# A change to a kernel

A Trainium2 kernel in raw Bass. Each change is traced through the code before it is run; then its result is given, and at the end why.

## The inputs

From the reference program:

~~~python
D_MODEL = 1024
BATCH = 1
SEQ = 1024
DEPTH = 2
DEC_BATCH = 1
DEC_SEQ = 64
PAST_LEN = 2048
CHUNK = 64
N_EVEN = (DEPTH + 1) // 2
N_ODD = DEPTH // 2
PLE_DIM = 256
D_A = D_MODEL // 2
CONV_W = 3
H_F = 8
HD_F = 64
D_F = H_F * HD_F
D_MIX = D_A + D_F
IN_COLS = 3 * D_A + 3 * D_F + H_F
IN_SPLITS = (D_A, 2 * D_A, 3 * D_A, 3 * D_A + D_F, 3 * D_A + 2 * D_F, 3 * D_A + 3 * D_F)
QBLK = 128
HD_R = 64
H_R = D_MODEL // HD_R
LORA_W = 64
LORA_A = 64
LORA_G = 128
D_FF = -(-8 * D_MODEL // (3 * 256)) * 256
NORM_EPS = 1e-6
GN_EPS = 64e-5
L2_EPS = 1e-12
NEG_INF = -1e30
RWKV_NAMES = ('r_mu', 'r_w_r', 'r_w_k', 'r_w_v', 'r_w_o', 'r_w0', 'r_w1', 'r_w2', 'r_a0', 'r_a1', 'r_a2',
              'r_g1', 'r_g2', 'r_k_k', 'r_k_a', 'r_r_k', 'r_ln_w', 'r_ln_b')
kernel_name = 'hybrid_conv_fox_rwkv7_stream_step'
~~~

The reference program's inputs, by name, type and shape:

~~~text
x_prompt: float32 [1, 1024, 1024]
x_sample: float32 [1, 64, 1024]
p_prompt: float32 [2, 1, 1024, 256]
p_sample: float32 [2, 1, 64, 256]
cache_k: float32 [1, 1, 2048, 8, 64]
cache_v: float32 [1, 1, 2048, 8, 64]
cache_logf: float32 [1, 1, 2048, 8]
state_conv: float32 [1, 1, 2, 512]
state_shift: float32 [1, 1, 1024]
state_wkv: float32 [1, 1, 16, 64, 64]
mix_norm_pre: float32 [2, 1024]
mix_norm_post: float32 [2, 1024]
ffn_norm_pre: float32 [2, 1024]
ffn_norm_post: float32 [2, 1024]
e_w_in: float32 [1, 1024, 3080]
e_b_f: float32 [1, 8]
e_conv_w: float32 [1, 3, 512]
e_w_out: float32 [1, 1024, 1024]
r_mu: float32 [1, 6, 1024]
r_w_r: float32 [1, 1024, 1024]
r_w_k: float32 [1, 1024, 1024]
r_w_v: float32 [1, 1024, 1024]
r_w_o: float32 [1, 1024, 1024]
r_w0: float32 [1, 1024]
r_w1: float32 [1, 1024, 64]
r_w2: float32 [1, 64, 1024]
r_a0: float32 [1, 1024]
r_a1: float32 [1, 1024, 64]
r_a2: float32 [1, 64, 1024]
r_g1: float32 [1, 1024, 128]
r_g2: float32 [1, 128, 1024]
r_k_k: float32 [1, 1024]
r_k_a: float32 [1, 1024]
r_r_k: float32 [1, 16, 64]
r_ln_w: float32 [1, 1024]
r_ln_b: float32 [1, 1024]
f_w_gate: float32 [2, 1024, 2816]
f_w_up: float32 [2, 1024, 2816]
f_w_down: float32 [2, 2816, 1024]
ple_norm: float32 [2, 1024]
ple_gate: float32 [2, 1024, 1024]
ple_proj: float32 [2, 256, 1024]
~~~

## The kernel

This version passes the check below. Parts that the changes do not touch are left out, as marked.

~~~python
from contextlib import ExitStack, contextmanager
import numpy as np
import concourse.bass as bass
from concourse import mybir
F32 = mybir.dt.float32
F32R = mybir.dt.float32r
BF16 = mybir.dt.bfloat16
U8 = mybir.dt.uint8
ALU = mybir.AluOpType
ACT = mybir.ActivationFunctionType
AX_X = mybir.AxisListType.X
P = 128
D = 1024
KT = D // P
# ... lines 15 to 18 left out
T = S0 + DEC
NCH = 3
CH = T // NCH
# ... lines 22 to 32 left out
C = 64
# ... lines 34 to 39 left out
SLOTS = 4
SLOT = HALF * P
WCOLS = KT * P
# ... lines 43 to 53 left out
MIXER = 2 * NF + 4 * KT + 2 * KT
CHUNKS = [3 * 8 + 5, 3 * 8 + 5 + MIXER + 6 + 4 * KT]
# ... lines 56 to 64 left out
NL = len(LEVELS) - 1
class Tally:
    def __init__(self, engine):
        self.engine, self.n, self.per, self.i = engine, {}, {}, None
    def val(self, name, off=0):
        base = self.n.get(name, 0) + off
        if self.per.get(name):
            return self.i * self.per[name] + base
        return base
    def some(self, name, off=0):
        return bool(self.per.get(name)) or self.n.get(name, 0) + off > 0
    def up(self, name, k=1):
        self.n[name] = self.n.get(name, 0) + k
        return self.val(name)
    @contextmanager
    def loop(self, times, **per):
        before = dict(self.n)
# ... lines 82 to 89 left out
    def unit(self):
        s = self.n.get("mm_done", 0) % 2
        return s, self.up("mm_done"), self.up(f"read{s}")
    def skip(self, units):
        for _ in range(units):
            self.unit()
    def chunk(self):
        slot = self.n.get("chunk", 0) % SLOTS
        self.up("chunk")
        return slot, self.up(f"w{slot}", 16)
    def skip_chunks(self, chunks):
        for _ in range(chunks):
            self.chunk()
def build_trunk(nc, I, O, stop=99):
    ctx = ExitStack()
    with ctx:
        def sb(name, shape, dt=F32):
            return ctx.enter_context(nc.sbuf_tensor(name, shape, dt))
        def sem(name):
            return ctx.enter_context(nc.semaphore(name))
        def scratch(name, shape):
            return nc.dram_tensor(name, shape, F32, kind="Internal").ap()
        with ExitStack() as rounded:
            Hr, Ar, Br, Wr, TMr, DWr = (rounded.enter_context(nc.sbuf_tensor(n, shape, F32R)) for n, shape in (
# ... lines 114 to 117 left out
        B = sb("B", [P, NF, T])
        W = sb("W", [P, SLOTS, WCOLS])
# ... lines 120 to 134 left out
        ps = ctx.enter_context(nc.psum_tensor("ps", [P, 8, 512], F32))
        Af = A[:, :, :].rearrange("p a n -> p (a n)")
        Bf = B[:, :, :].rearrange("p a n -> p (a n)")
        Tf = TM[:, :, :].rearrange("p a n -> p (a n)")
        Brf = Br[:, :, :].rearrange("p a n -> p (a n)")
        UPPER = {"first": (Br[:, NF - 1, 0:KT * P], TMr[:, 3, 0:KT * P]),
# ... lines 141 to 146 stand in the diff
            m = t.n.get("wh", 0)
            t.up("wh")
            return UPPER[t.stage][m % 2]
        def enter(t, stage):
            t.stage, t.n["wh"] = stage, 0
        WV = KT * DA
        wv, wvl, wvh = Bf[:, 8 * T:8 * T + WV], Brf[:, 8 * T:8 * T + WV], Brf[:, 12 * T:12 * T + WV]
        Hf = H[:, :, :].rearrange("p a n -> p (a n)")
# ... lines 155 to 160 stand in the diff
        EXP = [Tf[:, SEQ * j:SEQ * j + SEQ].rearrange("p (h n) -> p h n", h=2) for j in range(3)]
        EXPS = [Tf[:, SEQ * j:SEQ * j + 512].rearrange("p (a h n) -> p a h n", a=4, h=2) for j in range(3)]
        CKT = Bf[:, o_ + 32:o_ + 32 + 8 * (8 + NBLK)].rearrange("p (k h) -> p k h", h=HF)
        zcol = Bf[:, o_ + 240:o_ + 241]
        MB = [Hf[:, SEQ * f:SEQ * f + SEQ].rearrange("p (h n) -> p h n", h=2) for f in range(2)]
        MBS = [Hf[:, 512 * b:512 * b + P] for b in range(2)]
# ... lines 167 to 174 left out
        HEAD = [slice(0, C), slice(C, P)]
        Lb = [{n: B[:, 4 * u + j, :] for j, n in enumerate("rkwa")} for u in range(2)]
# ... lines 177 to 181 left out
        def part(cols):
# ... lines 183 to 189 left out
        for _ in range(2):
# ... lines 191 to 217 left out
        def c3(ap):
            return ap.rearrange("p (c n) -> p c n", c=NCH)
        def pset(s):
            return ps[:, NCH * s:NCH * s + NCH, 0:CH]
        d_cum = scratch("d_cum", [HF, SEQ])
        d_cums = scratch("d_cums", [HF, NALL])
        d_x = {n: scratch(f"d_{n}", [NPAIR, P, T]) for n in
               ("w", "a", "g", "r", "k", "sum")}
        d_h = scratch("d_h", [P, KT, T])
        d_y = scratch("d_y", [P, KT, T])
        d_bk = scratch("d_bk", [NPAIR, P, (NCHUNK + 1) * P])
        d_ar = scratch("d_ar", [NPAIR, P, (NCHUNK + 1) * P])
        d_v = scratch("d_v", [NPAIR, P, (NCHUNK + 1) * C])
        names = ["setup", "held", "x_in", "mm_done", "read0", "read1", "w_used", "wl_ready", "xh_ready", "xl_ready", "h_out", "h_in", "sq_ready", "sq_used", "rs_ready",
                 "normed", "h_ready", "pe_step", "act_step", "dve_step", "pool_step", "out_done",
# ... lines 233 to 239 stand in the diff
                 "y_out0", "y_out1", "y_in", "y_used", "mid_ready", "mid_hi", "mid_split", "o_all", "l_in", "l_out", "dve_p", "act_p", "pool_p", "gn_ready"]
        S = {n: sem(n) for n in names}
        for j in range(SLOTS):
            S[f"w{j}"] = sem(f"w{j}")
        block = ctx.enter_context(nc.Block())
        @block.sync
        def _(sp):
            t = Tally(sp)
            def chunk(src, n, rows=P):
                w = t.n.get("chunk", 0)
                slot = w % SLOTS
                t.up("chunk")
                if t.some("chunk", -3):
                    sp.wait_ge(S["w_used"], t.val("chunk", -3))
                sp.dma_start(W[0:rows, slot, 0:n], src).then_inc(S[f"w{slot}"], 16)
            for dst, src in ((cst[:, :], I["cst"]), (vec[:, :, :], I["vecs"]), (convw[:, :, :], I["convw"]),
                             (convs[:, :, :], I["convs"]), (bf[:, :], I["bf"]), (TM[:, 3, 0:len(LEVELS) * C], I["lvl"])):
                sp.dma_start(dst, src).then_inc(S["setup"], 16)
            for j in range(KT):
                sp.dma_start(H[:, j, :], I["x"][:, j, :]).then_inc(S["x_in"], 16)
            sp.dma_start(Bf[:, 8 * T:8 * T + KT * 512], I["wv"]).then_inc(S["wv_in"], 16)
            for j in range(2 * NA):
                chunk(I["wqk"][j], KT * P)
            chunk(I["wf"], KT * HF)
            for j in range(3 * NA):
                chunk(I["wconv"][j], KT * P)
            with t.loop(2, chunk=4) as i:
                for j in range(4):
                    chunk(I["wout"][bass.ds(i * 4 + j, 1)].rearrange("a p n -> (a p) n"), KT * P)
            def channel_mixer(l):
                for half in range(2):
                    with t.loop(HALF // 2, chunk=4) as i:
                        for j in range(4):
                            chunk(I["wgu"][l, bass.ds(i * 4 + (2 * HALF * half + j), 1)].rearrange("a p n -> (a p) n"), KT * P)
                    for j in range(2):
                        chunk(I["wgu"][l, 2 * HALF * (half + 1) - 2 + j], KT * P)
                    with t.loop(KT // 2, chunk=4) as i:
                        for j in range(2):
                            w2 = I["wdown"][l, bass.ds(i * 4 + (2 * j + half), 1)].rearrange("a p n -> (a p) n")
                            chunk(w2[:, 0:DOWN[0] * P], DOWN[0] * P)
                            chunk(w2[:, DOWN[0] * P:HALF * P], DOWN[1] * P)
                t.up("p_in", 16)
                sp.wait_ge(S["normed"], KT * (5 * l + 3) + 1)
                sp.dma_start(B[:, 0:NP_, :], I["p"][l]).then_inc(S["p_in"], 16)
                with t.loop(KT // 2, chunk=4) as i:
                    for j in range(2):
                        chunk(I["wpg"][l, bass.ds(i * 2 + j, 1)].rearrange("a p n -> (a p) n"), KT * P)
                        chunk(I["wpp"][l, bass.ds(i * 2 + j, 1)].rearrange("a p n -> (a p) n"), NP_ * P)
# ... lines 288 to 298 stand in the diff
                    chunk(I["wrkv"][bass.ds(i * 4 + j, 1)].rearrange("a p n -> (a p) n"), KT * P)
            with t.loop(2, chunk=4) as i:
                for j in range(4):
                    chunk(I["wo"][bass.ds(i * 4 + j, 1)].rearrange("a p n -> (a p) n"), KT * P)
            channel_mixer(1)
        @block.tensor
        def _(pe):
            t = Tally(pe)
            def first_use(ins):
                ins.then_inc(S["w_used"], 1)
            def unit(chunks, xs, cols=P, rows=P, ws=None):
                s, mm, rd = t.unit()
                pe.wait_ge(S[f"read{s}"], t.val(f"read{s}", -1))
                n, total = 0, sum(chunks)
                for count in chunks:
                    w = t.n.get("chunk", 0)
                    slot = w % SLOTS
                    t.up("chunk")
                    t.up("w_used")
                    pe.wait_ge(S[f"w{slot}"], t.up(f"w{slot}", 16))
                    for j in range(count):
                        for c in range(NCH):
                            ins = nc.tensor.matmul(
                                ps[0:cols, NCH * s + c, 0:CH], W[0:rows, slot, j * cols:(j + 1) * cols],
                                xs[n][0:rows, c * CH:(c + 1) * CH], start=(n == 0), stop=(n == total - 1))
                            if j == 0 and c == 0:
                                first_use(ins)
                        n += 1
                ins.then_inc(S["mm_done"], 1)
            def split_unit(xh, xl, cols=P, arriving=False, chunks=(KT,), mids=False):
# ... lines 329 to 331 left out
                for count in chunks:
                    slot, _ = t.chunk()
                    t.up("w_used")
                    pe.wait_ge(S["wl_ready"], t.up("wl_ready"))
                    wh, wl = wh_of(t), Wr[:, slot, 0:KT * P]
                    for j in range(count):
# ... lines 338 to 340 left out
                        if mids:
                            pe.wait_ge(S["mid_split"], t.up("mid_split"))
# ... lines 343 to 553 left out
            pe.wait_ge(S["o_read"], halves(2 * NA))
# ... lines 555 to 558 left out
            def channel_mixer():
# ... lines 560 to 565 left out
                for half in range(2):
# ... lines 567 to 577 left out
                    with t.loop(KT // 2 - 1, chunk=4, w_used=4, wl_ready=4, wh=4, mm_done=2, read0=1, read1=1,
# ... lines 579 to 581 left out
                enter(t, "mixer")
                norm()
                t.up("normed", KT)
                norm_direct()
                t.up("normed", KT)
                xh = [Br[:, NP_ + j, :] for j in range(KT)]
                for j in range(2):
                    split_unit(xh, xl, arriving=(j == 0))
                    if j == 0:
                        pe.wait_ge(S["p_in"], t.up("p_in", 16))
                    unit([NP_], [B[:, 0, :], B[:, 1, :]])
                with t.loop(KT // 2 - 1, chunk=4, w_used=4, wl_ready=2, wh=2, mm_done=4, read0=2, read1=2,
                            w0=16, w1=16, w2=16, w3=16):
                    for j in range(2):
                        split_unit(xh, xl)
                        unit([NP_], [B[:, 0, :], B[:, 1, :]])
            channel_mixer()
            if stop < 2:
                return
# ... lines 601 to 628 stand in the diff
            for n in range(2):
                t.up("xn_ready", KT)
                split_units(KT, xh, xlow[(n + 1) % 2])
            t.up("xn_ready", KT)
            enter(t, "value")
            pe.wait_ge(S["xl_ready"], t.up("xl_ready", KT))
            with t.loop(2, mm_done=12, read0=6, read1=6, key_sq=4, rk_ready=4, chunk=4, w_used=4, w0=16, w1=16, w2=16, w3=16,
                        wl_ready=4, wh=4):
                for u in range(4):
                    pe.wait_ge(S["key_sq"], t.up("key_sq"))
                    sums(k("pair"), TM[:, 1, :])
                    split_unit(xh, xlow[1])
                    pe.wait_ge(S["rk_ready"], t.up("rk_ready"))
# ... lines 642 to 644 left out
            def heads(g):
                return [(4 * g + a, a, h, slice(C * h, C * h + C)) for a in range(4) for h in range(2)]
# ... lines 647 to 649 left out
            def gram(c, g):
                if g == 0:
                    await_("z_dup")
                    pe.wait_ge(S["tok_read"], t.val("tok_read"))
                else:
                    pe.wait_ge(S["g_ready"], t.val("g_done"))
# ... lines 656 to 660 left out
                ins.then_inc(S["g_done"], 1)
                t.up("g_done")
            def turn_n(c, g):
                await_("g_ready")
                pe.wait_ge(S["n_ready"], t.val("n_done"))
                pe.wait_ge(S["oo_read"], t.val("oo_read", 1))
# ... lines 667 to 672 left out
                ins.then_inc(S["n_done"], 1)
            def token_major(c, g):
                pe.wait_ge(S["tok_read"], t.val("tok_read"))
                pe.wait_ge(S["g_ready"], t.val("g_done"))
# ... lines 677 to 682 left out
                ins.then_inc(S["tok_done"], 1)
                t.up("tok_read", 2)
            def y(c, l, g):
                await_("m_first" if l == 0 else "m_ready")
                if l == 0:
                    await_("n_ready")
                    if c:
                        await_("m_ready")
# ... lines 691 to 693 left out
                ins.then_inc(S["y_done"], 1)
            def z(l, g):
                await_("mt_ready")
                await_("y_ready")
# ... lines 698 to 700 left out
                ins.then_inc(S["z_done"], 1)
            def pu(g, a, r):
                return ps[r, PU_BANK + g, C * a:C * a + C]
            def from_state(c, g):
                await_("c_in")
# ... lines 706 to 741 left out
            def chunk(c, prepare=True):
                n = c + 1
                y(n, 0, 0)
                turn_n(n, 1)
                from_state(c, 0)
                y(n, 0, 1)
                z(0, 0)
                from_state(c, 1)
                z(0, 1)
                y(n, 1, 0)
                solve(c, 0)
                y(n, 1, 1)
                z(1, 0)
                solve(c, 1)
                token_major(n, 0)
                z(1, 1)
                y(n, 2, 0)
                outputs(c, 0)
                y(n, 2, 1)
                z(2, 0)
                to_state(c, 0)
                token_major(n, 1)
                z(2, 1)
                y(n, 3, 0)
                outputs(c, 1)
                y(n, 3, 1)
                z(3, 0)
                if prepare:
                    gram(c + 2, 0)
                z(3, 1)
                y(n, 4, 0)
                to_state(c, 1)
                y(n, 4, 1)
                z(4, 0)
                if prepare:
                    gram(c + 2, 1)
                z(4, 1)
                if prepare:
                    turn_n(c + 2, 0)
# ... lines 781 to 799 left out
            with t.loop(3, z_dup=4, g_done=8, g_ready=8, tok_read=16, n_done=8, m_first=8, m_ready=8 * NL, n_ready=8, mt_ready=8 * NL,
                        y_ready=8 * NL, c_in=8, a_ready=8, u_ready=8, oo_read=8):
# ... lines 802 to 831 left out
        def _(act):
# ... lines 833 to 904 left out
                        act.wait_ge(S["x_ready"], 2 * groups(p - 1, len(COLS) if f else FIRST_HALF[1]))
                    nc.scalar.activation(MB[f], ps[:, 0:2, :], ACT.Copy).then_inc(S["mb_read"], 1)
                else:
                    act.wait_ge(S["x_ready"], 2 * (groups(p - 1) if p > NA else groups(p - 1, FIRST_HALF[1])))
# ... lines 909 to 923 left out
                act.wait_ge(S["v_done"], groups(p, last) + 1)
# ... lines 925 to 961 left out
            def channel_mixer(l):
# ... lines 963 to 978 left out
                for half in range(2):
# ... lines 980 to 986 left out
                    if half == 0:
                        for j in range(KT):
                            s, mm, rd = t.unit()
                            act.wait_ge(S["mm_done"], mm)
                            if j < 2:
                                act.wait_ge(S["mid_split"], t.val("mid_ready"))
                            else:
                                act.wait_ge(S[f"y_out{j % 2}"], t.val(f"y_out{j % 2}"))
                            nc.scalar.activation(c3(TM[:, j % 2, :]), pset(s), ACT.Copy).then_inc(S[f"read{s}"], 1)
                            t.up(f"y_out{j % 2}", 16)
                act.wait_ge(S["mid_split"], t.val("mid_ready"))
# ... lines 998 to 1005 left out
                with t.loop(KT // 2, mm_done=4, read0=2, read1=2, h_ready=2) as i:
                    for j in range(2):
                        s, mm, rd = t.unit()
                        act.wait_ge(S["mm_done"], mm)
                        act.wait_ge(S["h_ready"], t.val("h_ready", -1))
                        nc.scalar.activation(c3(TM[:, j, :]), pset(s), ACT.Sigmoid).then_inc(S[f"read{s}"], 1)
                        t.up("h_ready")
                        t.skip(1)
            act.wait_ge(S["o_read"], halves(2 * NA))
# ... lines 1015 to 1019 left out
            act.wait_ge(S["h_ready"], t.val("h_ready"))
# ... lines 1021 to 1023 left out
            act.wait_ge(S["dve_p"], t.up("dve_p"))
            def mix(n, k0=0, k1=KT):
                for kt in range(k0, k1):
                    j = t.n.get("xn_tmp", 0) % 2
                    if t.some("xn_tmp", -1):
                        act.wait_ge(S["xn_ready"], t.val("xn_tmp", -1))
                    nc.scalar.activation(TM[:, j, :], A[:, kt, :], ACT.Copy,
                                         scale=mub[:, n, kt:kt + 1]).then_inc(S["xn_tmp"], 1)
                    t.up("xn_tmp")
            def stage_first(func, bias):
                for n in range(KT):
# ... lines 1035 to 1040 left out
                    nc.scalar.activation(c3(B[:, 18 + j, :]), pset(s), func,
                                         bias=v1(bias, n)).then_inc(S[f"read{s}"], 1)
            def stage(func=ACT.Copy, bias=None):
                with t.loop(2, mm_done=4, read0=2, read1=2, xs0=16, xs1=16, xs2=16, xs3=16) as i:
                    for j in range(4):
# ... lines 1046 to 1050 left out
                        nc.scalar.activation(c3(B[:, 18 + j, :]), pset(s), func, **kw).then_inc(S[f"read{s}"], 1)
            def staged(n, bufs):
# ... lines 1053 to 1056 left out
                t.up(f"xs{j}", 16)
                nc.scalar.activation(c3(B[:, 18 + j, :]), pset(s), ACT.Copy).then_inc(S[f"read{s}"], 1)
            def upper_mixed(b, kt):
                act.wait_ge(S["xn_ready"], t.val("xn_tmp", kt + 1 - KT))
                nc.scalar.activation(Hr[:, kt, :], B[:, 8 * b + kt, :], ACT.Copy).then_inc(S["xh_ready"], 1)
            def hidden(slot, rows, func):
# ... lines 1063 to 1079 stand in the diff
                upper_mixed(1, n)
            mix(2)
            for n in range(KT):
                staged(n, 2)
            for n in range(KT):
                upper_mixed(0, n)
            for n in range(KT):
                if n < 2:
                    mix(3, 4 * n, 4 * n + 4)
                staged(n, 2)
# ... lines 1090 to 1092 left out
            act.wait_ge(S["xn_ready"], t.val("xn_tmp"))
            with t.loop(2, l_in0=2 * 64, l_in1=2 * 64, act_p=16, dve_p=8, mm_done=12, read0=6, read1=6, key_scaled=4,
                        key_sq=4, key_max=4, key_log=4, xs0=64, xs1=64) as i:
                for u in range(4):
                    pair, key, L = i * 4 + u, key2[u % 2], Lb[u % 2]
                    act.wait_ge(S[f"l_in{u % 2}"], t.up(f"l_in{u % 2}", 64))
                    nc.scalar.activation(key, L["k"], ACT.Copy,
                                         scale=vec[:, V["kk"], bass.ds(pair, 1)]).then_inc(S["key_scaled"], 1)
                    act.wait_ge(S["key_scaled"], t.up("key_scaled"))
                    nc.scalar.activation(TM[:, 1, :], key, ACT.Square).then_inc(S["key_sq"], 1)
                    t.up("key_sq")
                    nc.scalar.activation(L["w"], L["w"], ACT.Copy, scale=-DECAY).then_inc(S["act_p"], 1)
# ... lines 1105 to 1110 left out
                    act.wait_ge(S["dve_p"], t.up("dve_p"))
                    nc.scalar.activation(expL, cumL, ACT.Exp).then_inc(S["act_p"], 1)
                    nc.scalar.activation(expnL, cumL, ACT.Exp, scale=-1.0).then_inc(S["act_p"], 1)
                    act.wait_ge(S["act_p"], t.up("act_p"))
# ... lines 1115 to 1118 left out
                    act.wait_ge(S["dve_p"], t.up("dve_p"))
                    nc.scalar.activation(L["w"], L["w"], ACT.Exp).then_inc(S["act_p"], 1)
# ... lines 1121 to 1125 left out
                    nc.scalar.activation(c3(B[:, 18 + u % 2, :]), pset(s), ACT.Copy).then_inc(S[f"read{s}"], 1)
                    s, mm, rd = t.unit()
                    act.wait_ge(S["mm_done"], mm)
                    nc.scalar.activation(c3(TM[:, 2, :]), pset(s), ACT.Copy).then_inc(S[f"read{s}"], 1)
            def half_of(bank, o):
                return ps[:, bank, o:o + 256].rearrange("p (a n) -> p a n", a=4)
            def take_y(g):
                act.wait_ge(S["y_done"], t.up("y_done"))
                nc.scalar.activation(Y[:, 4 * g:4 * g + 4, :], half_of(g, 0), ACT.Copy).then_inc(S["y_ready"], 1)
            def turned_n(c, g):
                act.wait_ge(S["n_done"], t.up("n_done"))
                nc.scalar.activation(AB[c % 2][:, 4 * g:4 * g + 4, :], half_of(OUT_BANK, 256 * g), ACT.Copy).then_inc(S["n_ready"], 1)
            def token_major(c, g):
                act.wait_ge(S["tok_done"], t.up("tok_done"))
                for h in range(2):
                    nc.scalar.activation(BKUV[c % 2][:, 4 * g:4 * g + 4, :, C * h:C * h + C],
                                         ps[:, PREP_BANK + h, :].rearrange("p (a j n) -> p a j n", a=4, j=2),
                                         ACT.Copy).then_inc(S["tok_read"], 1)
            def from_state(g):
                act.wait_ge(S["a_done"], t.up("a_done"))
                nc.scalar.activation(P1[:, 4 * g:4 * g + 4, :], half_of(PU_BANK + g, 0), ACT.Copy).then_inc(S["a_ready"], 1)
            def solved(c, g):
                act.wait_ge(S["u_done"], t.up("u_done"))
# ... lines 1149 to 1151 left out
                ins.then_inc(S["u_ready"], 1)
            def outputs(g, at):
                act.wait_ge(S["oo_done"], t.up("oo_done"))
                cols = slice(at, at + C) if isinstance(at, int) else bass.ds(at, C)
                nc.scalar.activation(A[:, 4 * g:4 * g + 4, cols], half_of(OUT_BANK, 256 * g), ACT.Copy).then_inc(S["oo_read"], 1)
            def chunk(c, at, prepare=True):
                n = c + 1
                take_y(0)
                turned_n(n, 1)
                from_state(0)
                take_y(1)
                from_state(1)
                take_y(0)
                solved(c, 0)
                take_y(1)
                solved(c, 1)
                token_major(n, 0)
                take_y(0)
                outputs(0, at)
                take_y(1)
                token_major(n, 1)
                take_y(0)
                outputs(1, at)
                take_y(1)
                take_y(0)
                take_y(1)
                if prepare:
                    turned_n(c + 2, 0)
            act.wait_ge(S["st_ready"], 1)
            act.sem_inc(S["oo_read"], 1)
# ... lines 1182 to 1224 left out
        def _(dve):
# ... lines 1226 to 1255 left out
            def split_chunk(off=0, n=KT * P):
                slot, landed = t.chunk()
# ... lines 1258 to 1262 left out
                w, wh = W[:, slot, 0:n], wh_of(t)[:, 0:n]
                step(nc.vector.tensor_copy(wh, w))
                nc.vector.tensor_tensor(Wr[:, slot, 0:n], w, wh, ALU.subtract).then_inc(S["wl_ready"], 1)
# ... lines 1266 to 1297 left out
                    nc.vector.tensor_tensor(H[:, j, :], H[:, j, :], A[:, j, :], ALU.add).then_inc(S["h_ready"], 1)
# ... lines 1299 to 1312 left out
            nc.vector.tensor_tensor(wvl, wv, wvh, ALU.subtract).then_inc(S["wv_ready"], 1)
# ... lines 1314 to 1335 left out
            nc.vector.tensor_scalar(full, full, -8.0, None, ALU.mult).then_inc(S["cum_ready"], 1)
# ... lines 1337 to 1364 left out
                nc.vector.tensor_copy(TM[:, 1, S0 - PAD:S0], convs[:, c, :]).then_inc(S["tm_free"], 1)
# ... lines 1366 to 1411 left out
                    dve.wait_ge(S["x_add"], g - groups(NA) + 1)
# ... lines 1413 to 1445 left out
            def channel_mixer(l):
# ... lines 1447 to 1452 left out
                def mid_tile(i, j, at, last=False):
# ... lines 1454 to 1463 left out
                    nc.vector.tensor_tensor(c3(TM[:, j, :]), pset(s), c3(TM[:, j, :]), ALU.mult).then_inc(S[f"read{s}"], 1)
                    dve.wait_ge(S[f"read{s}"], rd)
                    dve.sem_inc(S["mid_ready"], 1)
                    dve.wait_ge(S["mid_hi"], t.up("mid_hi"))
                    hi, lo = (Br[:, HALF * o + at, :] if i is None else
                              Br[:, bass.ds(i * 2 + (HALF * o + at), 1), :].rearrange("p a n -> p (a n)") for o in range(2))
                    nc.vector.tensor_tensor(lo, TM[:, j, :], hi, ALU.subtract).then_inc(S["mid_split"], 1)
                for half in range(2):
# ... lines 1472 to 1474 left out
                    with t.loop(HALF // 2 - 1, mm_done=4, read0=2, read1=2, chunk=4, w0=16, w1=16, w2=16, w3=16, wl_ready=4,
                                wh=4, dve_step=4, mid_hi=2) as i:
# ... lines 1477 to 1480 left out
                    for m in range(KT):
# ... lines 1482 to 1488 left out
                        if half:
                            dve.wait_ge(S["mm_done"], mm)
                            if m == 0:
                                dve.wait_ge(S["y_in"], t.up("y_in", 16 * KT))
                            nc.vector.tensor_tensor(c3(A[:, m, :]), pset(s), c3(A[:, m, :]), ALU.add).then_inc(S[f"read{s}"], 1)
# ... lines 1494 to 1500 left out
                def ple_tiles(i, last):
                    for j in range(2):
# ... lines 1503 to 1509 left out
                        nc.vector.tensor_tensor(c3(TM[:, j, :]), pset(s), c3(TM[:, j, :]), ALU.mult).then_inc(S[f"read{s}"], 1)
                        dve.wait_ge(S[f"read{s}"], rd)
                        h = H[:, KT - 2 + j, :] if last else H[:, bass.ds(i * 2 + j, 1), :].rearrange("p a n -> p (a n)")
                        nc.vector.tensor_tensor(h, h, TM[:, j, :], ALU.add).then_inc(S["h_ready"], 1)
                        t.up("h_ready")
                with t.loop(KT // 2 - 1, mm_done=4, read0=2, read1=2, h_ready=2, chunk=4, w0=16, w1=16, w2=16, w3=16,
                            wl_ready=2, wh=2, dve_step=2) as i:
# ... lines 1517 to 1522 left out
            dve.wait_ge(S["normed"], t.val("normed"))
            for g, c in enumerate((S0 - PAD - 1, T - 1)):
                ins = nc.vector.tensor_copy(last[:, g, :], A[:, :, c:c + 1].rearrange("p a n -> p (a n)"))
            ins.then_inc(S["shift_in"], 1)
            nc.vector.memset(A[:, :, P0 - 1:P0], 0.0)
# ... lines 1528 to 1534 stand in the diff
                if order >= 2 and k0 == 0:
                    dve.wait_ge(S["mm_done"], read_by[order - 2])
                for kt in range(k0, k1):
                    j = t.n.get("xn_tmp", 0) % 2
                    dve.wait_ge(S["xn_tmp"], t.up("xn_tmp"))
                    stt(B[:, 8 * (order % 2) + kt, 1:T], A[:, kt, 0:T - 1], vec[:, V["mu0"] + n, kt:kt + 1], TM[:, j, 1:T],
                        ALU.mult, ALU.add).then_inc(S["xn_ready"], 1)
                    t.up("xn_ready")
            def lower_mixed(b):
                for kt in range(KT):
                    dve.wait_ge(S["xh_ready"], t.up("xh_ready"))
                    nc.vector.tensor_tensor(Br[:, 8 * b + kt, :], B[:, 8 * b + kt, :], Hr[:, kt, :],
                                            ALU.subtract).then_inc(S["xl_ready"], 1)
                    t.up("xl_ready")
            def split_weights(done):
                slot, landed = t.chunk()
                if done:
                    dve.wait_ge(S["mm_done"], done)
                dve.wait_ge(S[f"w{slot}"], landed)
                w, wh = W[:, slot, 0:KT * P], wh_of(t)
                step(nc.vector.tensor_copy(wh, w))
# ... lines 1556 to 1570 stand in the diff
            lower_mixed(0)
            split_weights(mm0 + 27 + KT)
            dve.wait_ge(S["mm_done"], read_by[3])
            step(nc.vector.memset(B[:, 8:16, 0:1], 0.0))
            mix(5, 3, 0, 4)
            split_weights(mm0 + 27 + KT + 1)
            mix(5, 3, 4, 8)
            for m in range(KT + 3, 2 * KT):
                split_weights(mm0 + 27 + m - 1)
            enter(t, "value")
            dve.wait_ge(S["xs2"], 96)
            dve.wait_ge(S["xs3"], 96)
            lower_mixed(1)
            t.skip(43)
            dve.wait_ge(S["mm_done"], read_by[4])
# ... lines 1586 to 1593 left out
            with t.loop(2, l_in0=2 * 64, l_in1=2 * 64, act_p=16, dve_p=8, mm_done=12, read0=6, read1=6, dve_step=16,
                        key_rn=4, key_scaled=4, rk_ready=4, rn_used=4, pair_stored=4, sum_stored=4, pair_done=4,
                        chunk=4, w0=16, w1=16, w2=16, w3=16, wl_ready=4, wh=4) as i:
                for u in range(4):
                    pair, key, L = i * 4 + u, key2[u % 2], Lb[u % 2]
                    dve.wait_ge(S[f"l_in{u % 2}"], t.up(f"l_in{u % 2}", 64))
# ... lines 1600 to 1605 left out
                    stt(TM[:, 2, :], L["r"], vec[:, V["rk"], bass.ds(pair, 1)], L["k"], ALU.mult,
                        ALU.mult).then_inc(S["rk_ready"], 1)
# ... lines 1608 to 1614 left out
                    dve.wait_ge(S["act_p"], t.up("act_p"))
                    nc.vector.tensor_tensor_scan(cumL, reset, L["w"], 0.0, ALU.mult, ALU.add).then_inc(S["dve_p"], 1)
                    dve.wait_ge(S["dve_p"], t.up("dve_p"))
                    nc.vector.tensor_tensor(L["w"], cumL, L["w"], ALU.subtract).then_inc(S["dve_p"], 1)
# ... lines 1619 to 1624 left out
                    dve.wait_ge(S["act_p"], t.up("act_p"))
                    for dst, x, y in zip(chunks(ar_out, o=C), tokens(L["r"]), tokens(expL)):
                        nc.vector.tensor_tensor(dst, x, y, ALU.mult)
                    dve.wait_ge(S["act_p"], t.up("act_p"))
# ... lines 1629 to 1632 left out
                    dve.wait_ge(S["act_p"], t.up("act_p"))
# ... lines 1634 to 1649 left out
                dve.sem_inc(S["c_in"], 1)
# ... lines 1651 to 1690 left out
                nc.vector.tensor_tensor(st, half_of(PU_BANK + g, 0), st, ALU.add).then_inc(S["st_read"], 1)
# ... lines 1692 to 1694 left out
            def chunk(c, at, prepare=True):
                n, m = c + 1, c + 2
                turn_first(n, 0)
                turn_first(n, 1)
                for l in range(2):
                    take_z(n, l, 0)
                    take_z(n, l, 1)
                take_z(n, 2, 0)
                new_state(at, 0)
                take_z(n, 2, 1)
                take_z(n, 3, 0)
                if prepare:
                    first_m(m, 0)
                take_z(n, 3, 1)
                if prepare:
                    masked(m, 0, 0)
                new_state(at, 1)
                if prepare:
                    masked(m, 0, 1)
                take_z(n, 4, 0)
                if prepare:
                    first_m(m, 1)
                    masked(m, 1, 0)
                    masked(m, 1, 1)
                take_z(n, 4, 1)
# ... lines 1720 to 1764 left out
                nc.vector.tensor_tensor(out, dev, gate, ALU.mult).then_inc(S["gn_ready"], 1)
# ... lines 1766 to 1768 left out
        def _(pool):
# ... lines 1770 to 1798 left out
            pool.wait_ge(S["out_done"], t.val("out_done"))
            pool.sem_inc(S["logf_out"], 1)
            for c in range(NA):
                pool.wait_ge(S["tm_free"], t.up("tm_free"))
# ... lines 1803 to 1807 left out
            def sample_cache(i):
                pool.dma_start(CK[i], I["ck"][:, i, :]).then_inc(S[f"kv_in{i % 3}"], 16)
                pool.dma_start(CV[i], I["cv"][:, :, i * P:i * P + P]).then_inc(S[f"kv_in{i % 3}"], 16)
            for i in range(1, NA):
                pool.wait_ge(S["bias_in0"], 32 * i)
                bias(i)
            pool.dma_start(cumk, d_cums).then_inc(S["cumk_in"], 16)
            sample_cache(2)
            nc.gpsimd.memset(QN, 0.0).then_inc(S["pool_step"], 1)
# ... lines 1817 to 1819 left out
            pool.wait_ge(S["pool_step"], t.up("pool_step"))
            for h, r in enumerate(HEAD):
                ins = nc.gpsimd.tensor_copy(QN[r, :, r], B[r, 0:NA, S0:T])
            ins.then_inc(S["qn_ready"], 1)
            for i in range(2):
                pool.wait_ge(S["s_read"], pieces(2 * i + 2))
                sample_cache(i)
            pool.wait_ge(S["v_done"], groups(NA + 1))
            sample_cache(3)
            pool.wait_ge(S["v_done"], groups(2 * NA))
            pool.dma_start(H[:, :, :], I["x"]).then_inc(S["h_in"], 16)
            def lend_h(l):
                for j in range(KT):
                    pool.wait_ge(S["h_ready"], 24 * l + j + 1)
# ... lines 1834 to 1844 left out
                for j in range(KT):
                    pool.dma_start(A[:, j, :], d_y[:, j, :]).then_inc(S["y_in"], 16)
# ... lines 1847 to 1849 left out
            def finish_y():
                pool.wait_ge(S["h_ready"], 48)
                pool.sem_inc(S["held"], 1)
                store(O["y"], H[:, :, :])
                pool.wait_ge(S["out_done"], t.val("out_done"))
            lend_h(0)
            if stop < 2:
                pool.wait_ge(S["h_ready"], 24)
                pool.sem_inc(S["held"], 1)
                store(O["y"], H[:, :, :])
                pool.wait_ge(S["out_done"], t.val("out_done"))
                return
            pool.wait_ge(S["h_ready"], 24)
            pool.dma_start(d_h, H[:, :, :]).then_inc(S["hs_out"], 16)
# ... lines 1864 to 1867 left out
            def keep(name):
                with t.loop(2, mm_done=4, read0=2, read1=2, xs0=16, xs1=16, xs2=16, xs3=16) as i:
                    for j in range(4):
                        s, mm, rd = t.unit()
                        pool.wait_ge(S[f"read{s}"], rd)
                        pool.sem_inc(S["held"], 1)
# ... lines 1874 to 1881 stand in the diff
                    for j in range(2):
                        s, mm, rd = t.unit()
                        pool.wait_ge(S[f"read{s}"], rd)
                        pool.sem_inc(S["held"], 1)
                        pool.dma_start(d_x[name][bass.ds(i * 2 + j, 1)].rearrange("a p n -> (a p) n"),
                                       B[:, 18 + j, :]).then_inc(S[f"xs{j}"], 16)
# ... lines 1888 to 1891 left out
            def load_pair(i):
                for n in "rkwa":
                    pool.dma_start(Lb[i % 2][n], d_x[n][i]).then_inc(S[f"l_in{i % 2}"], 16)
# ... lines 1895 to 1898 left out
            for i in range(NPAIR):
                t.skip(1)
# ... lines 1901 to 1920 left out
            pool.wait_ge(S["st_ready"], 1)
            def load_chunk(c, at):
                for src, dst, n in ((d_bk, ZB[c % 2][:, :, 0:P], P), (d_ar, ZA[c % 4][:, :, C:C + P], P),
                                    (d_v, ZV[c % 2][:, :, C:P], C)):
                    cols = slice(at * n, at * n + n) if isinstance(at, int) else bass.ds(at * n, n)
                    pool.dma_start(dst, src.rearrange("a p n -> p a n")[:, :, cols]).then_inc(S[f"zi{c % 2}"], 16)
            def double_chunk(c):
# ... lines 1928 to 1930 left out
                nc.gpsimd.tensor_copy(ZA[c % 4][:, :, 0:C], ZA[c % 4][:, :, P:P + C]).then_inc(S["z_dup"], 1)
            def init_m(c):
                nc.gpsimd.tensor_copy(Ms[c % 2], k("ident2").rearrange("p (a n) -> p a n", a=1)
                                      .to_broadcast([P, NPAIR, C])).then_inc(S["m_init"], 1)
            def chunk(c, at, prepare=True, load=True):
                pool.wait_ge(S["u_done"], t.up("u_done", 2))
                pool.sem_inc(S["held"], 1)
                if prepare:
                    init_m(c + 2)
                pool.wait_ge(S["tok_done"], t.up("tok_done", 2))
                pool.sem_inc(S["held"], 1)
                if load:
                    load_chunk(c + 3, at + 3)
                    double_chunk(c + 3)
# ... lines 1945 to 1950 left out
            pool.wait_ge(S["tok_done"], t.up("tok_done", 2))
            load_chunk(2, 2)
            double_chunk(2)
            pool.wait_ge(S["hs_out"], 16)
            pool.dma_start(H[:, :, :], d_h).then_inc(S["hs_in"], 16)
# ... lines 1956 to 1969 left out
                    pool.sem_inc(S["state_out"], 1)
# ... lines 1971 to 1999 left out
def kernel(**inputs):
    import concourse.bacc as bacc
    from concourse.bass_utils import run_bass_kernel_spmd
    X = {n: np.asarray(a) for n, a in inputs.items()}
# ... lines 2004 to 2009 left out
    def tiles(w, cols=P):
# ... lines 2011 to 2019 left out
    rows = {"mu%d" % n: X["r_mu"][0, n] for n in range(6)}
# ... lines 2021 to 2026 left out
        rows[short] = X[name][0]
# ... lines 2028 to 2050 left out
        "lw1": tiles(X["r_w1"][0], C)[0], "lw2": X["r_w2"][0], "la1": tiles(X["r_a1"][0], C)[0], "la2": X["r_a2"][0],
# ... lines 2052 to 2059 left out
    feed, ins = {}, {}
# ... lines 2061 to 2063 left out
        ins[n] = nc.dram_tensor("in_" + n, a.shape, mybir.dt.from_np(a.dtype), kind="ExternalInput").ap()
# ... lines 2065 to 2088 left out
~~~

## The check

Each version is built for the chip and then run in the instruction-level simulator with its race detector on. The run must end, and the outputs must be finite and agree with the reference within bounds. A version can fail by a data race, a semaphore race, a deadlock, NaN or inf, wrong values, a read of memory that it has not written, or a refusal by the build. The simulator fills memory that was never written with NaN and refuses most reads of bytes that still belong to an earlier tile. The race detector takes semaphore waits and drains, with what follows from them, as order. Queue order serves between TensorE's matmuls and transposes, except in the row-tile case below; on another engine it does not order a compute instruction's write after an earlier compute instruction's read, whatever the distance. It also counts as data races, when nothing orders them, two engines on one PSUM bank and 32-partition quadrant, reads included; two matmuls from different row tiles of one tiling mode into one bank and quadrant; and two Pool instructions in which different Q7 cores both read or both write the same 16 partitions, the cores being counted from each operand's start partition. A wait on an engine's compute instruction covers its earlier compute instructions. Most reads of SBUF or PSUM bytes last written under another tensor's name are refused, padding included.

## Change 1, to the kernel above

~~~diff
--- before.py
+++ after.py
@@ -141,6 +141,7 @@
                  "out": (Br[:, 16, 0:KT * P], Br[:, 17, 0:KT * P]),
                  "mixer": (TMr[:, 2, 0:KT * P], TMr[:, 3, 0:KT * P]),
                  "down": (DWr[:, 0, :], DWr[:, 1, :]),
+                 "lora": (TMr[:, 2, 0:KT * P], TMr[:, 3, 0:KT * P]),
                  "rkv": (TMr[:, 2, 0:KT * P], TMr[:, 3, 0:KT * P]),
                  "value": (Br[:, 20, 0:KT * P], Br[:, 21, 0:KT * P])}
         def wh_of(t):
@@ -155,6 +156,8 @@
         BIAS = [Bf[:, 12 * T + SEQ * h:12 * T + SEQ * h + SEQ] if h < 2 else Af[:, SEQ * h:SEQ * h + SEQ] for h in range(HF)]
         full, cump = Bf[0:HF, 12 * T:12 * T + NALL], Bf[0:HF, 12 * T + NALL:12 * T + NALL + SEQ]
         DWf = DW[:, :, :].rearrange("p a n -> p (a n)")
+        LOW = slice(C, P)
+        TWIN = [Br[:, 17, :], DWr[:, :, :].rearrange("p a n -> p (a n)")[:, 0:T]]
         o_ = 16 * T + 9 * 512
         TOP = [[Bf[:, o_ + 16 * b + 8 * h:o_ + 16 * b + 8 * h + 8] for h in range(2)] for b in range(2)]
         QN = Af[:, HF * SEQ + 32:HF * SEQ + 32 + NA * P].rearrange("p (a n) -> p a n", a=NA)
@@ -233,7 +236,7 @@
                  "wv_in", "wv_ready", "v_ready", "tm_free", "ax_ready", "gate_ready", "p_in",
                  "cum_ready", "cum_out", "cum_in", "lf_e", "logf_out", "ckt_done", "ckt_ready", "mb_done", "mb_read", "x_add", "x_ready", "v_done", "r_log", "r_ready", "qn_ready", "sel_ready", "cumk_in", "kv_in2", "kv_in3", "turn_done", "stage_in", "staged", "s_done", "s_read", "p_ready", "e_ready",
                  "pt_done", "pt_read", "o_done", "o_read", "ot_done", "ot_read", "bias_in0", "bias_in1", "kv_in0", "kv_in1", "attn_pair",
-                 "xn_ready", "xn_tmp", "hs_out", "hs_in", "xs0", "xs1", "xs2", "xs3", "key_sq", "rk_ready", "gn_in", "dev_sq",
+                 "xn_ready", "xn_tmp", "twin_in", "hid_raw", "hid_hi", "hid_ready", "hs_out", "hs_in", "xs0", "xs1", "xs2", "xs3", "key_sq", "rk_ready", "gn_in", "dev_sq",
                  "b_out", "key_scaled", "sum_out", "pair_done", "pair_stored", "sum_stored", "rn_used", "key_max", "key_log", "key_rn", "l_in0", "l_in1", "gn_in0", "gn_in1", "mean_in", "gn_used", "shift_in", "conv_out",
                  "zi0", "zi1", "z_dup", "g_done", "g_ready", "m_init", "tok_done", "tok_read", "n_done", "n_ready", "mt_done", "mt_ready", "a_done", "a_ready", "u_done", "u_ready", "st_done", "oo_done", "oo_read", "st_read", "m_ready", "m0_ready", "y_done", "y_ready",
                  "z_done", "t_done", "m_first", "c_done", "c_ready", "c_u", "c_st", "c_in", "chunk_done", "st_ready", "state_in", "state_out", "pa_done", "pb_done",
@@ -288,11 +291,25 @@
             channel_mixer(0)
             if stop < 2:
                 return
-            chunk(I["lw1"], KT * C)
-            chunk(I["lw2"], D, C)
-            chunk(I["la1"], KT * C)
-            chunk(I["la2"], D, C)
+            def twin_columns(src):
+                slot = t.n.get("chunk", 0) % SLOTS
+                t.up("chunk")
+                sp.wait_ge(S["w_used"], t.val("chunk", -4))
+                dst = W[:, slot, 0:KT * P].rearrange("p (k h n) -> p k h n", h=2, n=C)
+                cols = src.rearrange("p (k n) -> p k n", n=C)
+                sp.dma_start(dst[:, :, 0, :], cols).then_inc(S[f"w{slot}"], 16)
+                sp.dma_start(dst[:, :, 1, :], cols).then_inc(S["twin_in"], 16)
+            def twin_rows(src):
+                slot = t.n.get("chunk", 0) % SLOTS
+                t.up("chunk")
+                sp.wait_ge(S["w_used"], t.val("chunk", -4))
+                sp.dma_start(W[0:C, slot, 0:D], src).then_inc(S[f"w{slot}"], 16)
+                sp.dma_start(W[C:P, slot, 0:D], src).then_inc(S["twin_in"], 16)
+            twin_columns(I["lw1"])
+            twin_columns(I["la1"])
             chunk(I["lg1"], KT * P)
+            twin_rows(I["lw2"])
+            twin_rows(I["la2"])
             chunk(I["lg2"], D)
             with t.loop(3 * KT // 4, chunk=4) as i:
                 for j in range(4):
@@ -601,28 +618,61 @@
             norm_direct()
             t.up("normed", KT)
             X = [[B[:, 8 * b + j, :] for j in range(KT)] for b in range(2)]
-            def lora(b, first, rows, out):
-                pe.wait_ge(S["xn_ready"], t.up("xn_ready", KT))
-                unit([KT], X[b], cols=rows)
-                s = (t.n["mm_done"] - 1) % 2
-                pe.wait_ge(S[f"read{s}"], t.val(f"read{s}"))
-                w = t.n.get("chunk", 0)
-                slot = w % SLOTS
-                t.up("chunk")
+            def lora_in(b, twin):
+                s, mm, rd = t.unit()
+                pe.wait_ge(S[f"read{s}"], t.val(f"read{s}", -1))
+                slot, landed = t.chunk()
                 t.up("w_used")
-                pe.wait_ge(S[f"w{slot}"], t.up(f"w{slot}", 16))
+                pe.wait_ge(S[f"w{slot}"], landed)
+                if twin:
+                    pe.wait_ge(S["twin_in"], 16 * twin)
+                for j in range(KT):
+                    pe.wait_ge(S["xn_ready"], t.up("xn_ready"))
+                    for c in range(NCH):
+                        ins = nc.tensor.matmul(ps[:, NCH * s + c, 0:CH], W[:, slot, j * P:(j + 1) * P],
+                                               X[b][j][:, c * CH:(c + 1) * CH], start=(j == 0), stop=(j == KT - 1))
+                        if j == 0 and c == 0:
+                            first_use(ins)
+                ins.then_inc(S["mm_done"], 1)
+            def lora_out(q):
+                slot, _ = t.chunk()
+                t.up("w_used")
+                pe.wait_ge(S["wl_ready"], t.up("wl_ready"))
+                pe.wait_ge(S["hid_ready"], q + 1)
+                wh, wl = wh_of(t), Wr[:, slot, 0:D]
+                for m in range(KT):
+                    s, mm, rd = t.unit()
+                    pe.wait_ge(S[f"read{s}"], t.val(f"read{s}", -1))
+                    for n, w in enumerate((wh, wl)):
+                        for c in range(NCH):
+                            ins = nc.tensor.matmul(ps[:, NCH * s + c, 0:CH], w[:, m * P:(m + 1) * P],
+                                                   TWIN[q][:, c * CH:(c + 1) * CH], start=(n == 0), stop=(n == 1))
+                            if m == 0 and n == 0 and c == 0:
+                                first_use(ins)
+                    ins.then_inc(S["mm_done"], 1)
+            def lora_gate(out, rd3):
+                slot, landed = t.chunk()
+                t.up("w_used")
+                pe.wait_ge(S[f"w{slot}"], landed)
+                pe.wait_ge(*rd3)
                 for m in range(KT):
                     s, mm, rd = t.unit()
                     pe.wait_ge(S[f"read{s}"], t.val(f"read{s}", -1))
                     for c in range(NCH):
-                        ins = nc.tensor.matmul(ps[:, NCH * s + c, 0:CH], W[0:rows, slot, m * P:(m + 1) * P],
-                                               out[0:rows, c * CH:(c + 1) * CH], start=True, stop=True)
+                        ins = nc.tensor.matmul(ps[:, NCH * s + c, 0:CH], W[:, slot, m * P:(m + 1) * P],
+                                               out[:, c * CH:(c + 1) * CH], start=True, stop=True)
                         if m == 0 and c == 0:
                             first_use(ins)
                     ins.then_inc(S["mm_done"], 1)
-            lora(0, 0, C, B[:, 16, :])
-            lora(1, 0, C, B[:, 17, :])
-            lora(0, 0, P, B[:, 16, :])
+            enter(t, "lora")
+            lora_in(0, 1)
+            lora_in(1, 2)
+            lora_in(0, 0)
+            s3 = (t.n["mm_done"] - 1) % 2
+            gate_hidden = (S[f"read{s3}"], t.val(f"read{s3}"))
+            lora_out(0)
+            lora_out(1)
+            lora_gate(B[:, 16, :], gate_hidden)
             xh = [Hr[:, j, :] for j in range(KT)]
             xlow = [[Br[:, 8 * b + j, :] for j in range(KT)] for b in range(2)]
             enter(t, "rkv")
@@ -1063,17 +1113,26 @@
                 s, mm, rd = t.unit()
                 act.wait_ge(S["mm_done"], mm)
                 nc.scalar.activation(c3(B[:, slot, :])[0:rows], pset(s)[0:rows], func).then_inc(S[f"read{s}"], 1)
+            def twin_hidden(q, func):
+                if q:
+                    act.wait_ge(S["hid_ready"], q)
+                s, mm, rd = t.unit()
+                act.wait_ge(S["mm_done"], mm)
+                nc.scalar.activation(c3(B[:, 16, :]), pset(s), func).then_inc(S[f"read{s}"], 1)
+                act.wait_ge(S[f"read{s}"], rd)
+                nc.scalar.activation(TWIN[q], B[:, 16, :], ACT.Copy).then_inc(S["hid_hi"], 1)
             mix(1)
-            hidden(16, C, ACT.Tanh)
             mix(4)
+            twin_hidden(0, ACT.Tanh)
+            mix(5)
+            twin_hidden(1, ACT.Copy)
+            mix(0)
+            act.wait_ge(S["hid_ready"], 2)
+            hidden(16, P, ACT.Sigmoid)
             stage_first(ACT.Sigmoid, "w0")
             for j in range(4):
                 t.up(f"xs{j}", 16)
-            hidden(17, C, ACT.Copy)
-            mix(5)
             stage(ACT.Sigmoid, bias="a0")
-            hidden(16, P, ACT.Sigmoid)
-            mix(0)
             act.wait_ge(S["hs_out"], 16)
             for n in range(KT):
                 staged(n, 4)
@@ -1528,7 +1587,7 @@
             nc.vector.tensor_copy(A[:, :, S0 - 1:S0].rearrange("p a n -> p (a n)"), vec[:, V["shift"], :]).then_inc(S["dve_p"], 1)
             dve.wait_ge(S["dve_p"], t.up("dve_p"))
             mm0 = t.n["mm_done"]
-            read_by = [mm0 + 1, mm0 + 10, mm0 + 19, mm0 + 35, mm0 + 43, mm0 + 51]
+            read_by = [mm0 + 1, mm0 + 2, mm0 + 3, mm0 + 35, mm0 + 43, mm0 + 51]
             nc.vector.memset(B[:, 0:16, 0:1], 0.0).then_inc(S["dve_step"], 1)
             dve.wait_ge(S["dve_step"], t.up("dve_step"))
             def mix(order, n, k0=0, k1=KT):
@@ -1556,15 +1615,26 @@
                 nc.vector.tensor_tensor(Wr[:, slot, 0:KT * P], w, wh, ALU.subtract).then_inc(S["wl_ready"], 1)
                 t.up("wl_ready")
             t.n["chunk"] = t.n["w0"] = t.n["w1"] = t.n["w2"] = t.n["w3"] = 0
-            t.skip_chunks(CHUNKS[1] - 4 * KT)
-            enter(t, "rkv")
+            def lower_hidden(q):
+                dve.wait_ge(S["hid_hi"], q + 1)
+                nc.vector.tensor_tensor(TWIN[q][LOW], B[LOW, 16, :], TWIN[q][LOW], ALU.subtract).then_inc(S["hid_ready"], 1)
+            t.skip_chunks(CHUNKS[1] - 4 * KT - 3)
+            enter(t, "lora")
             mix(0, 1)
             mix(1, 4)
+            dve.wait_ge(S["twin_in"], 48)
+            split_weights(0)
+            lower_hidden(0)
             mix(2, 5)
+            dve.wait_ge(S["twin_in"], 64)
+            split_weights(0)
+            lower_hidden(1)
             mix(3, 0)
-            split_weights(0)
+            t.skip_chunks(1)
+            enter(t, "rkv")
+            split_weights(mm0 + 11)
             lower_mixed(1)
-            split_weights(0)
+            split_weights(mm0 + 19)
             mix(4, 2)
             for m in range(2, KT + 1):
                 split_weights(mm0 + 27 + m - 1)
@@ -1874,8 +1944,8 @@
                         pool.dma_start(d_x[name][bass.ds(i * 4 + j, 1)].rearrange("a p n -> (a p) n"),
                                        B[:, 18 + j, :]).then_inc(S[f"xs{j}"], 16)
                         t.up(f"xs{j}", 16)
+            t.skip(3)
             for name in "wag":
-                t.skip(1)
                 keep(name)
             for name in "rk":
                 with t.loop(4, mm_done=2, read0=1, read1=1, xs0=16, xs1=16) as i:
~~~

### Trace

1. The diff, in order.
   - `UPPER["lora"]` aliases `TMr` 2 and 3.
   - `LOW` is partitions 64..127. `TWIN[0]` is `Br[:,17,:]`; `TWIN[1]` is the first T columns of flattened `DWr`.
   - New semaphores are `twin_in`, `hid_raw`, `hid_hi` and `hid_ready`.
   - Sync queue: four twin loads, each two DMAs (one on `w{slot}`, one on `twin_in`), order lw1, la1, lg1, lw2, la2, lg2, with wait `t.val("chunk", -4)`.
   - TensorE: `lora_in` three times, `lora_out` twice, `lora_gate`.
   - ScalarE: `twin_hidden`, reordered mixes.
   - VectorE: `read_by`, `lower_hidden`, two extra `split_weights`, chunk skips.
   - Pool: the three skips are moved ahead of `keep`.

2. Unit counts. The old order gave 1+8 three times, so 27 units. The new order gives `lora_in` mm0+1, 2, 3, `lora_out(0)` 4..11, `lora_out(1)` 12..19, gate 20..27. `read_by` of mm0+1, +2, +3 matches. ScalarE takes 3 units, then `stage_first`, `stage` and `staged`, which is 27. Pool does `t.skip(3)` and then three keeps of 8. All four agree.

3. Upper-half weight tiles. Both VectorE and TensorE enter "lora" and take TM 2, then TM 3; then "rkv" resets `wh` to 0. Is TM 2 overwritten while `lora_out(0)` reads it? `split_weights(mm0+11)` waits for its last unit, and `split_weights(mm0+19)` does the same for TM 3. Closed by those constants.

4. Chunk counts on VectorE. `CHUNKS[1] - 4*KT` lies after all six low-rank chunks. Less 3 it points at lw2, then la2, and `skip_chunks(1)` passes lg2. Each chunk adds 16 to its own `w{slot}`, since the second twin DMA goes to `twin_in`. The counts hold.

5. Hidden values. `twin_hidden(0)` fills B 16 on all partitions from PSUM, waits `read{s}`, writes all of `TWIN[0]`, and raises `hid_hi`. `lower_hidden(0)` waits for it and rewrites only the low half as B minus rounded. Both inputs start at partition 64, so they share a quadrant. `twin_hidden(1)` waits `hid_ready` ≥ 1 before B 16 is rewritten, and `hidden(16, P, Sigmoid)` waits for 2. Columns and rows of the weights are doubled, so the contraction over 128 rows gives weights times (high + low). `TWIN` is written and read under the r-named tensors. The arithmetic is right.

6. Could the new order deadlock? The VectorE path is mixes 0 and 1, split lw2, lower 0, mix 2 (needs mm0+1), split la2, lower 1, mix 3 (needs mm0+2). la2 needs `w_used` ≥ N+1, where N is the chunk index of lw1, and `lora_in(0,1)` provides it. ScalarE reaches unit 3 after mix 5 has been consumed and after `mix(0)`. No cycle appears in the printed lines.

7. Slot reuse. The ordinary loader does `t.up("chunk")` and then waits `t.val("chunk", -3)`. For chunk w that is `w_used` ≥ w-2, so chunk w-3 has had its first matmul. TensorE matmuls complete in program order, as the Trainium skill's tensor engine page states, so every matmul of chunk w-4, the old occupant, is finished.

   The twin loaders wait `t.val("chunk", -4)`, which is `w_used` ≥ w-3. Only the first use of chunk w-4 itself is then known to be done. Does any other line cover its remaining reads?

8. Test with la1, chunk N+1, slot (N+1) % 4. Its wait is `w_used` ≥ N-2. The chunks just before lw1 end wpg, wpp, wpg, wpp at N-4..N-1, so the old occupant N-3 is a wpp chunk. It is read by `unit([NP_], [B[:, 0, :], B[:, 1, :]])`, which raises `w_used` at `j == 0 and c == 0`, the first of NP_ × NCH = 2 × 3 = 6 matmuls. The value N-2 is reached right there.

   The other five matmuls, including those reading columns 128..255 for j = 1, may still be reading `W[:, slot, ...]` when both la1 DMAs write the slot. Earlier sync waits do not help: chunk N-1 waited `w_used` ≥ N-3, and lw1 waits the same value, which orders even less. No wait on `mm_done` or `read` stands between. Nothing orders the write after those reads.

9. The same with la2, chunk N+4, over lw1, chunk N. The wait is `w_used` ≥ N+1, raised by the first of the 24 matmuls of `lora_in(0, 1)`; the other 23 read all 1024 columns. Here the gap is wide: those matmuls wait tile by tile on `xn_ready`, and la2 can land among them. That access would also replace lw1 values in use. lw1 over the wpg chunk N-4 has the same wait, but the `w_used` line in `split_unit` is left out.

10. A second weakness is `twin_in`. TensorE waits 16 for lw1 and 32 for la1, yet lw1, la1 and even lw2 may be in flight together, as their issue waits only on older chunks. The Trainium skill's DMA page says that two DMAs sharing one semaphore can fill each other's count. So the wait for 16 can be met by parts of two loads. This is a semaphore race met at `lora_in`, after the slot overwrite of step 8.

11. Weighing. Counts, arithmetic, aliases and progress all hold. The reuse wait is one chunk short for every twin load, and the wpp slot is overwritten with its reads unordered on every schedule; that comes earlier than the shared `twin_in` wait. The expected report is a data race between a sync DMA write into W and TensorE reads of the same slot, with a semaphore race on `twin_in` as the next candidate.

Verdict before the run: it fails with a data race (chance of passing: 4 in 100).

### Result

The version failed with a data race.

~~~text
RaceCondition: Single-core race (core 0)
WRITE(W) without proper synchronization with prior op READ(W_r) which is PE instruction #8604, but this WRITE is only synchronized with PE instructions through #8596. The current op is SDMA packets on HWDGE queue of SP (qSPDynamicHW) engines 0,1,2,3,4,5,6,7,8,9,10,11,12,13,14,15 (#137 on engine 0).
Prior Instruction I-6323 :  PE Matmult out=[dt.float32@ps_set+2560:[[4096, 128], [1, 364]]] in=[dt.float32r@B_r_set+2912:[[24024, 128], [1, 364]], dt.float32r@W_r_set+1024:[[4096, 128], [1, 128]]] start_tensor_calc=False stop_tensor_calc=False tile_size=(128, 128) tile_position=(0, 0) 
Current Instruction I-393 :  SP DMACopy wait:S[w_used]>=118 out=[dt.float32@W_set+1024:[[4096, 128], [128, 8], [1, 64]]] in=[dt.float32@in_lw1_set:[[64, 1024], [1, 1], [1, 64]]] queue=qSPDynamicHW mode=Copy oob_is_err=True cce_op=AluOpType.bypass single_packet=False ant_dge_precooked=False  update:S[w1]+=16
~~~

## Trying a fix

Steps 7 and 9 found it: lw1 (slot 1, `w_used` ≥ 118) may land after #8596, while `split_unit` still reads W_r+1024 in #8604. Twin loaders need offset -3 (119 here). Step 10's shared `twin_in` needs separate semaphores for lw1/la1, and likewise for lw2/la2.

~~~diff
--- before.py
+++ after.py
@@ -237,5 +237,5 @@
                  "cum_ready", "cum_out", "cum_in", "lf_e", "logf_out", "ckt_done", "ckt_ready", "mb_done", "mb_read", "x_add", "x_ready", "v_done", "r_log", "r_ready", "qn_ready", "sel_ready", "cumk_in", "kv_in2", "kv_in3", "turn_done", "stage_in", "staged", "s_done", "s_read", "p_ready", "e_ready",
                  "pt_done", "pt_read", "o_done", "o_read", "ot_done", "ot_read", "bias_in0", "bias_in1", "kv_in0", "kv_in1", "attn_pair",
-                 "xn_ready", "xn_tmp", "twin_in", "hid_raw", "hid_hi", "hid_ready", "hs_out", "hs_in", "xs0", "xs1", "xs2", "xs3", "key_sq", "rk_ready", "gn_in", "dev_sq",
+                 "xn_ready", "xn_tmp", "twin_in0", "twin_in1", "hid_hi", "hid_ready", "hs_out", "hs_in", "xs0", "xs1", "xs2", "xs3", "key_sq", "rk_ready", "gn_in", "dev_sq",
                  "b_out", "key_scaled", "sum_out", "pair_done", "pair_stored", "sum_stored", "rn_used", "key_max", "key_log", "key_rn", "l_in0", "l_in1", "gn_in0", "gn_in1", "mean_in", "gn_used", "shift_in", "conv_out",
                  "zi0", "zi1", "z_dup", "g_done", "g_ready", "m_init", "tok_done", "tok_read", "n_done", "n_ready", "mt_done", "mt_ready", "a_done", "a_ready", "u_done", "u_ready", "st_done", "oo_done", "oo_read", "st_read", "m_ready", "m0_ready", "y_done", "y_ready",
@@ -292,23 +292,23 @@
             if stop < 2:
                 return
-            def twin_columns(src):
+            def twin_columns(src, q):
                 slot = t.n.get("chunk", 0) % SLOTS
                 t.up("chunk")
-                sp.wait_ge(S["w_used"], t.val("chunk", -4))
+                sp.wait_ge(S["w_used"], t.val("chunk", -3))
                 dst = W[:, slot, 0:KT * P].rearrange("p (k h n) -> p k h n", h=2, n=C)
                 cols = src.rearrange("p (k n) -> p k n", n=C)
                 sp.dma_start(dst[:, :, 0, :], cols).then_inc(S[f"w{slot}"], 16)
-                sp.dma_start(dst[:, :, 1, :], cols).then_inc(S["twin_in"], 16)
-            def twin_rows(src):
+                sp.dma_start(dst[:, :, 1, :], cols).then_inc(S[f"twin_in{q}"], 16)
+            def twin_rows(src, q):
                 slot = t.n.get("chunk", 0) % SLOTS
                 t.up("chunk")
-                sp.wait_ge(S["w_used"], t.val("chunk", -4))
+                sp.wait_ge(S["w_used"], t.val("chunk", -3))
                 sp.dma_start(W[0:C, slot, 0:D], src).then_inc(S[f"w{slot}"], 16)
-                sp.dma_start(W[C:P, slot, 0:D], src).then_inc(S["twin_in"], 16)
-            twin_columns(I["lw1"])
-            twin_columns(I["la1"])
+                sp.dma_start(W[C:P, slot, 0:D], src).then_inc(S[f"twin_in{q}"], 16)
+            twin_columns(I["lw1"], 0)
+            twin_columns(I["la1"], 1)
             chunk(I["lg1"], KT * P)
-            twin_rows(I["lw2"])
-            twin_rows(I["la2"])
+            twin_rows(I["lw2"], 0)
+            twin_rows(I["la2"], 1)
             chunk(I["lg2"], D)
             with t.loop(3 * KT // 4, chunk=4) as i:
@@ -626,5 +626,5 @@
                 pe.wait_ge(S[f"w{slot}"], landed)
                 if twin:
-                    pe.wait_ge(S["twin_in"], 16 * twin)
+                    pe.wait_ge(S[f"twin_in{twin - 1}"], 16)
                 for j in range(KT):
                     pe.wait_ge(S["xn_ready"], t.up("xn_ready"))
@@ -1623,9 +1623,9 @@
             mix(0, 1)
             mix(1, 4)
-            dve.wait_ge(S["twin_in"], 48)
+            dve.wait_ge(S["twin_in0"], 32)
             split_weights(0)
             lower_hidden(0)
             mix(2, 5)
-            dve.wait_ge(S["twin_in"], 64)
+            dve.wait_ge(S["twin_in1"], 32)
             split_weights(0)
             lower_hidden(1)
~~~

With -3, a load waits for the first matmul after its slot's old occupant. Loads lw2 and la2 then issue after TensorE's waits on lw1 and la1, so each pair can share a semaphore, with counts 16 and 32. The later wait closes no cycle: la2 needs only the first matmul of `lora_in(1, 2)`, fed by the second mix. Replacing unused `hid_raw` keeps the semaphore total. Left-out readers of TM, B or DW could still hide a second fault. Chance of passing: 77 in 100.

The patched version passed the check.

The run confirms the whole patch in the check; on a chip it was not run. It cures the slot fault: the wait now names a matmul issued after the old occupant's last read. The change stays whole, and each twin load gives up the overlap with the tail of that occupant's reads. No run tried the split of `twin_in` alone, so its need is not proven by one. The plain `chunk` loader needs no mending.

## Why change 1 failed

The deciding rule comes from the code, where `first_use` raises `w_used` on a chunk's first matmul, and from the Trainium skill's tensor engine page: matmuls start and complete in program order. The plain `chunk` loader's -3 protected these slots before the change.

A chip would be exposed too: chunk 120 waits for the same `w_used` value as lw1, so nothing further delays lw1's DMA.

The trace in hindsight. The forecast before the first run was right. Step 7 decided it, and its arithmetic holds.

Step 8 followed la1 over the wpp chunk, which has the same cause. The reported pair is lw1 over the wpg chunk, which step 9 named but left open because the `w_used` line in `split_unit` is left out. The message settles that doubt.

Step 10's second fault, the shared `twin_in`, never showed in a run. The rule supports it: la1's increment is ordered neither after TensorE's wait for 16 nor after the increments of lw1 that this wait counts. In the patched version lw1 and la1 have `twin_in0` and `twin_in1`. Loads lw2 and la2 can reuse these, because each issues after a matmul that follows TensorE's wait on the earlier load.

To carry over. When a new loader reuses a slot ring guarded by a first-use counter, work out which chunk the wait value names: it must come after the slot's old occupant, unless another wait covers the occupant's last read, since the occupant's own first use leaves its other reads open.
